# A change to a kernel

A Trainium2 kernel in raw Bass. Each change is traced through the code before it is run; then its result is given, and at the end why.

## The inputs

From the reference program:

~~~python
D_MODEL = 1024
BATCH = 1
SEQ = 512
DEPTH = 1
N_MIXERS = 2
N_ATTN_LAYERS = (DEPTH + N_MIXERS - 1) // N_MIXERS
N_FOURIER_LAYERS = DEPTH // N_MIXERS
N_DIFF_HEADS = 8
DIFF_HEAD_DIM = D_MODEL // N_DIFF_HEADS // 2
DIFF_V_DIM = 2 * DIFF_HEAD_DIM
Q_BLOCK = 128
N_FOURIER_GROUPS = 4
FOURIER_GROUP_DIM = D_MODEL // N_FOURIER_GROUPS
N_EXPERT_GROUPS = 4
EXPERTS_PER_GROUP = 4
N_EXPERTS = N_EXPERT_GROUPS * EXPERTS_PER_GROUP
EXPERT_TOP_K = 2
D_EXPERT = D_MODEL // 2
N_ADA = 6
ADA_INIT_SCALE = 0.5
EPS = 1e-6
DEPTH_2 = 2
N_ATTN_HEADS = 8
HEAD_DIM = D_MODEL // 16
ATTN_DIM = N_ATTN_HEADS * HEAD_DIM
FORGET_BIAS_MEAN = 3.0
POOL_WINDOWS = (2, 4, 8, 16)
N_POOL_GROUPS = len(POOL_WINDOWS)
POOL_GROUP_DIM = D_MODEL // 8
POOL_DIM = N_POOL_GROUPS * POOL_GROUP_DIM
EVEN_IN_DIM = 3 * ATTN_DIM + N_ATTN_HEADS + POOL_DIM
EVEN_MIX_DIM = ATTN_DIM + POOL_DIM
CONV_DIM = D_MODEL
CONV_WIDTH = 31
D_FF = 2816
FFN_CONV_WIDTH = 3
N_EVEN = (DEPTH_2 + 1) // 2
def setup_inputs(seed=0):
    out = dict(first_inputs(seed))
    for name, value in second_inputs(seed + 1).items():
        if name != "x":
            out[name + "_2"] = value
    return out
def setup_inputs(seed=0):
    import zlib
    import numpy as np
    out = dict(_drawn_inputs(seed))
    spreads = {}
    factors = {'norm_mix': 5.969,
     'norm_ffn': 4.306,
     'attn_lam_q1': 200.0,
     'attn_lam_k1': 53.16,
     'attn_lam_q2': 8.0,
     'attn_lam_k2': 8.0,
     'attn_subln': 6.316,
     'router_group_b': 8.0,
     'router_expert_b': 8.0,
     'even_q_norm_g_2': 6.118,
     'even_k_norm_g_2': 4.964,
     'odd_dw_b_2': 3.254,
     'odd_ln_b_2': 6.627,
     'ffn_conv_b_2': 3.172}
    for name, (base, spread) in spreads.items():
        noise = np.random.default_rng([zlib.crc32(name.encode()), seed]).standard_normal(out[name].shape)
        drawn = base * np.exp(spread * noise) if base else spread * noise
        out[name] = __import__('jax').numpy.asarray(drawn.astype(out[name].dtype))
    for name, factor in factors.items():
        out[name] = (out[name] * factor).astype(out[name].dtype)
    return out
~~~

## The kernel

This version passes the check below. Parts that the changes do not touch are left out, as marked.

~~~python
from contextlib import ExitStack
import concourse.bass as bass
from concourse import mybir
F32 = mybir.dt.float32
F32R = mybir.dt.float32r
I32 = mybir.dt.int32
U32 = mybir.dt.uint32
ALU = mybir.AluOpType
ACT = mybir.ActivationFunctionType
AX = mybir.AxisListType
P = 128
T = 512
NT = T // P
D = 1024
KC = D // P
H = 8
DH = 64
NE = 16
NG = 4
# ... lines 20 to 22 left out
FC = FF // P
WIN = (2, 4, 8, 16)
TAPS = 31
SLOTS = 4
AHEAD = 2
# ... lines 28 to 34 left out
LATE = 2
COPIES = 2 * NE - LATE
ZERO_AT = KC + 3
Y_ZEROED = 1 + 16 * 2 * NT
# ... lines 39 to 44 stand in the diff
POOL_TAPS = 9
SHIFTS = 4
GROUPS = P // 32
PE_SETS = 3
NEXT_SETS = 5
# ... lines 50 to 53 left out
SPLIT_AT = (4, 6)
# ... lines 55 to 67 left out
        self.at, self.n = {}, 0
# ... lines 69 to 74 left out
CONST = Cols([("eps", 1), ("eps2", 1), ("one", 1), ("pick", NT * P), ("ident", P), ("upto", P), ("before", P), ("dist", 2 * T - P), ("causal", P),
# ... lines 76 to 82 left out
class Stream:
    def __init__(self, sem, name, src, raw, hi, lo, loaded=None, before=0):
        self.src, self.raw, self.hi, self.lo = src, raw, hi, lo
        self.loaded = [sem(f"{name}_loaded{s}") for s in range(SLOTS)] if loaded is None else loaded
        self.before = before
        self.hi_done = sem(f"{name}_hi_done")
        self.lo_done = sem(f"{name}_lo_done")
        self.used = sem(f"{name}_used")
# ... lines 91 to 96 left out
    def split_hi(self, act, i, c):
        s = c % SLOTS
        act.wait_ge(self.loaded[s], i * 16 + (self.before + 16 * (c // SLOTS + 1)))
        act.wait_ge(self.used, i * SLOTS + (c + 1))
        act.activation(self.hi[:, s, :], self.raw[:, s, :], ACT.Copy).then_inc(self.hi_done, 1)
    def split_lo(self, dve, i, c):
        s = c % SLOTS
        dve.wait_ge(self.hi_done, i * SLOTS + (c + 1))
        dve.tensor_tensor(self.lo[:, s, :], self.raw[:, s, :], self.hi[:, s, :].bitcast(F32),
                          ALU.subtract).then_inc(self.lo_done, 1)
    def ready(self, pe, i, c):
        pe.wait_ge(self.lo_done, i * SLOTS + (SLOTS + c + 1))
    def multiplied(self, eng, i, c):
        eng.wait_ge(self.used, i * SLOTS + (SLOTS + c + 1))
    def parts(self, c, k, n=P):
        s = c % SLOTS
        return self.hi[:, s, k * n:(k + 1) * n], self.lo[:, s, k * n:(k + 1) * n]
class ExpertStream:
    def __init__(self, sem, src, ring, hi, lo, loaded):
        self.src, self.ring, self.hi, self.lo = src, ring, hi, lo
        self.loaded = loaded
        self.hi_done = sem("m_hi_done")
        self.lo_done = sem("m_lo_done")
        self.used = sem("m_used")
# ... lines 121 to 124 left out
    def split_hi(self, act, base, lap, c):
        loaded, before = self.loaded[c % RING]
        act.wait_ge(loaded, lap * 16 + (before + 16 * (c // RING + 1)))
        act.wait_ge(self.used, base + (c + 1))
        act.activation(self.hi[c % PARTS_M], self.ring[:, c % RING], ACT.Copy).then_inc(self.hi_done, 1)
    def split_lo(self, dve, base, c):
        dve.wait_ge(self.hi_done, base + (c + 1))
        dve.tensor_tensor(self.lo[c % PARTS_M], self.ring[:, c % RING], self.hi[c % PARTS_M].bitcast(F32),
                          ALU.subtract).then_inc(self.lo_done, 1)
    def ready(self, pe, base, c):
        pe.wait_ge(self.lo_done, base + (RING + c + 1))
    def multiplied(self, eng, base, c):
        eng.wait_ge(self.used, base + (PARTS_M + c + 1))
    def parts(self, c, k, n):
        return self.hi[c % PARTS_M][:, k * n:(k + 1) * n], self.lo[c % PARTS_M][:, k * n:(k + 1) * n]
def build(nc, a, out):
    ctx = ExitStack()
    with ctx:
        def sb(name, shape, dt=F32, stack=ctx):
            return stack.enter_context(nc.sbuf_tensor(name, shape, dt))
        def sem(name):
            return ctx.enter_context(nc.semaphore(name))
# ... lines 147 to 149 left out
        with ExitStack() as st:
            h_hi = sb("h_hi", [P, KC, T], F32R, stack=st)
# ... lines 152 to 156 left out
        with ExitStack() as st:
            tmp = sb("tmp", [P, 4, T], stack=st)
# ... lines 159 to 165 left out
        ones = sb("ones", [P, P])
# ... lines 167 to 170 left out
        scrap = sb("scrap", [P, 2])
        at_p = tmp
        junk = sb("junk", [P, 2, P])
        std, rstd = junk[:, 0], junk[:, 1]
# ... lines 175 to 206 left out
        with ExitStack() as st:
# ... lines 208 to 221 left out
            r_kept = const[:, CONST["before"].start:CONST["before"].start + T]
# ... lines 223 to 228 left out
        with ExitStack() as st:
            gv_hi = sb("gv_hi", [P, FC, T], F32R, stack=st)
            gv_lo = sb("gv_lo", [P, FC, T], F32R, stack=st)
        with ExitStack() as st:
            with ExitStack() as st2:
                act_out = sb("act_out", [P, KC, T], stack=st2)
            blocks = act_out[:].rearrange("p k (n c) -> p (k n) c", c=32)
            c_lo = sb("c_lo", [P, KC, T], F32R, stack=st)
            c_hi = sb("c_hi", [P, KC, T], F32R, stack=st)
            conv = sb("conv", [P, KC, T], stack=st)
            prod = sb("prod", [P, 4, T], stack=st)
            sig = sb("sig", [P, 2, T], stack=st)
            part = sb("part", [P, 2, T], stack=st)
            m_kept, d_mean, d_mean_sq, d_var = sig[:, 0], part[:, 1, 0:P], part[:, 1, P:2 * P], part[:, 1, 2 * P:3 * P]
            shifted = sb("shifted", [P, 2, GROUPS, SHIFTS * (LAST_SETS - 1) + T], stack=st)
            glu = sb("glu", [P, 2, TAPS - 1 + T], stack=st)
            taps_w = sb("taps_w", [P, 32 + GROUPS * (PE_SETS * (KC - 2) + NEXT_SETS + LAST_SETS)], stack=st)
        with ExitStack() as st:
            with ExitStack() as st2:
                e0_hi = sb("e0_hi", [P, KC, P], F32R, stack=st2)
                e0_lo = sb("e0_lo", [P, KC, P], F32R, stack=st2)
                sb("h_tok_at", [P, 2 * KC * P], stack=st2)
                h_tok = sb("h_tok", [P, NT, D], stack=st2)
# ... lines 252 to 296 left out
        ps = ctx.enter_context(nc.psum_tensor("ps", [P, 8, T], F32))
        SSQ, RB, FIRST = 7, 6, 4
# ... lines 299 to 324 left out
        def PR(name, i=0, w=None):
            s = PARAM[name]
            return param[:, s] if w is None else param[:, s.start + i:s.start + i + w]
        def PR_at(name, i, per=1, off=0):
            s = PARAM[name]
            at = i * per + (s.start + off)
            return param[:, at:at + 1] if isinstance(i, int) else param[:, bass.ds(at, 1)]
        sa = Stream(sem, "a", a["w_a"], raw, w_hi, w_lo)
        def sems(names):
            return [sem(n) for n in names.split()]
        in_const, in_x, in_x1, in_param, in_c = sems("in_const in_x in_x1 in_param in_c")
        in_ada = [sem(f"in_ada{f}") for f in range(KC)]
        in_late = [sem(f"in_late{s}") for s in range(SLOTS)]
        sb_ = Stream(sem, "b", a["w_b"], raw, w_hi, w_lo, in_late, 16 * KC)
        fetched = [sem(f"fetched{s}") for s in range(2)]
        sm = ExpertStream(sem, a["w_m"], ring, [w_hi[:, s] for s in range(SLOTS)] + [m_hi[:, s] for s in range(PARTS_M - SLOTS)],
# ... lines 341 to 345 left out
        late_done = sem("late_done")
        x_new, sq_done, sq_free = sems("x_new sq_done sq_free")
        std_done, rstd_done, rms_step, rb_done = sems("std_done rstd_done rms_step rb_done")
        t_done, hhi_done, hlo_done = sems("t_done hhi_done hlo_done")
# ... lines 350 to 357 left out
        route, route_sel, route_exp, rounds_done = sems("route route_sel route_exp rounds_done")
# ... lines 359 to 366 left out
        y_loaded = in_ada
        late_step, late_hi_done, late_lo_done, y_last_added = lam_step, std_split, route_sel, shift_done
        out_sem = sem("out_sem")
# ... lines 370 to 376 stand in the diff
        sel_done = sem("sel_done")
        c_stored, c_spread = in_c, y_loaded
        win_step, mix_step, mixed_done, pool_mm = sems("win_step mix_step mixed_done pool_mm")
# ... lines 380 to 384 left out
        z_done, r_kept_done = sems("z_done r_kept_done")
        pe_taps = sem("pe_taps")
        taps_in, blocks_done = w2_in, sel_done
        m_spread, d_squared, m_rows, d_new = g_tr, g_pt, g_nm, g_exp
        shifted_in = [sem(f"shifted_in{p}") for p in range(2)]
        sig_done, glu_done, dve_tap, prod_done, part_step, part_done, centred, ln_silu = sems(
            "sig_done glu_done dve_tap prod_done part_step part_done centred ln_silu")
        def shifted_rows(p, g, first, sets):
# ... lines 393 to 397 left out
        def _(sp):
# ... lines 399 to 428 left out
            sp.wait_ge(x_new, 1)
# ... lines 430 to 477 left out
            sp.wait_ge(x_new, 5 * KC)
            sp.dma_start(taps_w[:], a["taps_w"]).then_inc(taps_in, 16)
            def shift_rows_of(q, p, first, sets, groups=GROUPS):
                sp.wait_ge(glu_done, q + 3)
                for g in range(groups):
                    sp.dma_start(*shifted_rows(p, g, first, sets)).then_inc(shifted_in[p], 16)
# ... lines 484 to 498 left out
            for n, m in enumerate(LAST_FIRST):
                sp.wait_ge(x_new, 6 * KC + n + 1)
# ... lines 501 to 503 left out
        def _(act):
            norm = [0]
            def rms_square(n, j, k, ready=None, src=x, sem=x_new):
                if j == 0:
                    sqrt_table()
                if ready is not None:
                    act.wait_ge(sem, ready + j + 1)
                act.wait_ge(sq_free, KC * n + j + 1)
                act.activation(tmp[:, j % 4], src[:, k], ACT.Square).then_inc(sq_done, 1)
            def squares_of_both(ready):
                def plain(k):
                    act.wait_ge(x_new, ready + k + 1)
                    act.activation(a_hi[:, k], x[:, k], ACT.Copy, scale=gain_e[:, k:k + 1]).then_inc(plain_hi, 1)
                def square(k):
                    act.wait_ge(sq_free, KC * 2 + max(4, 2 * k - 2))
                    act.activation(tmp[:, k % 4], x[:, k], ACT.Square).then_inc(sq_done, 1)
# ... lines 520 to 525 left out
                sb_.split_hi(act, 0, 1)
                for k in range(KC // 2, KC):
                    square(k)
                sb_.split_hi(act, 0, 2)
# ... lines 530 to 535 stand in the diff
            def gained_hi(k, f, ready):
                act.wait_ge(x_new, ready + k + 1)
                act.activation(h_hi[:, k], x[:, k], ACT.Copy, scale=PR("ffn_norm", f * KC + k, 1)).then_inc(hhi_done, 1)
            def split_and_square(stream, i, c0, blocks, n, ready, done=0, behind=None, gain=None):
                for c in range(KC + 1):
                    if done <= c < blocks:
                        stream.split_hi(act, i, c0 + c + AHEAD)
                    if c:
                        if gain is not None:
                            gained_hi(c - 1, gain, ready)
                        rms_square(n, c - 1, c - 1, ready)
                    if behind is not None and c in behind:
                        behind[c]()
# ... lines 549 to 554 stand in the diff
                    if bias is None:
                        ins = act.activation(h_hi[:, k], tmp[:, k % 4], ACT.Copy)
                    else:
                        ins = act.activation(h_hi[:, k], tmp[:, k % 4], ACT.Identity, bias=bias(k))
                    ins.then_inc(hhi_done, 1)
                    if k in after:
                        sb_.split_hi(act, 0, after[k])
            act.wait_ge(ones_done, 1)
            act.activation(scrap[:, 1:2], ones[:, 0:1], ACT.Silu)
# ... lines 564 to 567 left out
            for k in range(KC):
# ... lines 569 to 571 left out
                act.activation(tmp[:, k % 4], x[:, k], ACT.Square).then_inc(sq_done, 1)
# ... lines 573 to 575 left out
            for k in range(KC):
                act.wait_ge(t_done, k + 1)
                act.activation(h_hi[:, k], tmp[:, k % 4], ACT.Identity, bias=mod[:, k:k + 1]).then_inc(hhi_done, 1)
                sa.split_hi(act, 0, k + 1)
            def stage_bias(h):
                if h >= 2:
                    act.wait_ge(s_free, NT * (h - 1))
                act.activation(hd_bias[:, h % 2], C("dist"), ACT.Copy, scale=C("slope", h, 1)).then_inc(hd_ready, 1)
# ... lines 584 to 589 left out
            for b in range(2 * NT):
# ... lines 591 to 595 left out
                act.activation(v[:, t, n * T:(n + 1) * T], ps[:, b], ACT.Copy).then_inc(v_out, 1)
# ... lines 597 to 602 left out
            def exps(g, half):
                act.wait_ge(nm_ready, g + 1)
                act.activation(at_p[:, g % 2 * 2 + half], at_p[:, g % 2 * 2 + half], ACT.Exp,
                               bias=at_nm[:, g % 2, half:half + 1],
# ... lines 607 to 624 left out
            def o_hi(h):
                act.wait_ge(o_tr, h + 1)
                act.activation(h_hi[:, h], ps[:, o_bank(h)], ACT.Copy, scale=subln[:, 0:1]).then_inc(hhi_done, 1)
            act.wait_ge(lam_mm, 1)
            act.activation(lam_exp[:], ps[:, RB, LAM_AT:LAM_AT + 2], ACT.Exp).then_inc(lam_e, 1)
# ... lines 630 to 665 left out
            def gain_diagonals():
                act.wait_ge(mod_done, KC + 1)
                for k in range(KC):
                    act.activation(gain_diag[k], C("ident"), ACT.Copy, scale=scale2[:, k:k + 1]).then_inc(gain_diag_done, 1)
# ... lines 670 to 686 left out
            for t in range(NT):
                act.wait_ge(h_turned, t + 1)
                act.activation(h_tok[:, t].rearrange("p (b c) -> p b c", b=2), ps[:, turned_at(t):turned_at(t) + 2], ACT.Copy,
                               scale=r_tok[:, t:t + 1]).then_inc(h_tok_done, 1)
# ... lines 691 to 777 left out
            def ln_qk(i, key):
                act.wait_ge(b_ms, 2 * i + key + 1)
                bank = SSQ if i else 2 + key
                act.activation(sq2[:, key], ps[:, bank], ACT.Ln, bias=C("eps")).then_inc(b_ln, 1)
            def exp_qk(i, key):
                act.wait_ge(b_ln, 2 * i + key + 1)
                act.activation(sq2[:, key], sq2[:, key], ACT.Exp, scale=-0.5).then_inc(b_rt, 1)
            def evict_u(i):
                sb_.multiplied(act, 0, U2 + 3 * i)
                act.activation(u2[:, i, 16:], ps[:, 1], ACT.Copy).then_inc(u2_done, 1)
            def pooled_hi(g):
                act.wait_ge(pool_mm, g + 1)
                act.activation(a_hi[:, NG + g], ps[:, SSQ], ACT.Copy, scale=PR("pool_scale", g, 1)).then_inc(hhi_done, 1)
            def first_neg_c():
                act.wait_ge(g_ck, 1)
                act.activation(nck[:, 0], ps[:, 0], ACT.Copy).then_inc(g_nck, 1)
# ... lines 794 to 805 left out
            def g_out_hi(both):
                i, q = both // NT, both % NT
                act.wait_ge(g_o, both + 1)
                act.activation(a_hi[:, i, q * P:(q + 1) * P], ps[:, RB, 0:P], ACT.Copy).then_inc(g_hi, 1)
            act.wait_ge(f_step, 2)
            act.activation(fl[:, 2], fl[:, 1], ACT.Exp, scale=-1.0).then_inc(f_exp, 1)
# ... lines 812 to 861 left out
            def ffn_act(f, n, t_at, i0, c0):
                rms_std(n)
                sb_.split_hi(act, i0, c0 + AHEAD)
                def up(it, first):
                    for c in range(SLOTS):
# ... lines 867 to 871 left out
                        act.activation(tmp[:, c], ps[:, c], ACT.Identity,
                                       scale=PR_at("ffn_w", it, 6, 3 * p + (f * 2 + val) * 3 * FC + 2),
                                       bias=PR_at("ffn_b", it, 2, p + (f * 2 + val) * FC)).then_inc(tap0, 1)
                        if val:
                            act.wait_ge(conv_done, it * 4 + (f * 2 * FC + 4 + c))
                            act.activation(tmp[:, c - 1], tmp[:, c - 1], ACT.Silu).then_inc(silu2, 1)
                            act.wait_ge(gv_done, it * 2 + (f * FC + p + 1))
                            at = slice(p, p + 1) if first else bass.ds(it * 2 + p, 1)
                            act.activation(gv_hi[:, at], tmp[:, c:c + 1], ACT.Copy).then_inc(ghi_done, 1)
# ... lines 881 to 883 left out
                last = FC if f == 0 else FC - AHEAD
                i1, c1 = i0 + 2 * FC // SLOTS, c0
                with act.Fori(0, FC // SLOTS) as it:
                    for c in range(SLOTS):
                        sb_.split_hi(act, it + i1, c1 + c + AHEAD)
# ... lines 889 to 898 stand in the diff
                        sb_.split_hi(act, 22, 2 + c + AHEAD)
                    if c % 2:
# ... lines 901 to 906 stand in the diff
                            for g in range(GROUPS // 2, GROUPS):
                                act.dma_start(*shifted_rows(p, g, 0, LAST_SETS)).then_inc(shifted_in[p], 16)
                            continue
                        act.wait_ge(glu_done, it * 2 + (2 + p + 1))
                        act.activation(part[:, p], glu[:, p, 0:T], ACT.Identity, bias=PR_at("dw_b", it, 2, p),
                                       scale=PR_at("dw_w", it, 2 * TAPS, p * TAPS)).then_inc(prod_done, 1)
                        for j in range(1, POOL_TAPS):
                            if j in SPLIT_AT:
                                sb_.split_hi(act, it + 22, 2 + c + 3 + SPLIT_AT.index(j))
                            n = p * (POOL_TAPS - 1) + j - 1
# ... lines 917 to 922 stand in the diff
            conv_act(KC // 2 - 1, False, True)
            sqrt_table()
            act.wait_ge(m_spread, GSTEPS + 1)
            act.activation(m_kept, ps[:, 0], ACT.Copy).then_inc(d_squared, 1)
            for j, k in enumerate(CENTRED):
# ... lines 928 to 936 left out
            act.activation(std, d_var, ACT.Sqrt, bias=C("eps")).then_inc(std_done, 1)
            sb_.split_hi(act, 26, 2 + AHEAD)
            for k in range(KC):
                act.wait_ge(t_done, 5 * KC + k + 1)
                act.activation(act_out[:, k], tmp[:, k % 4], ACT.Silu, bias=PR("ln_b", k, 1)).then_inc(ln_silu, 1)
                act.wait_ge(ln_silu, k + 1)
                act.activation(c_hi[:, k], act_out[:, k], ACT.Copy).then_inc(hhi_done, 1)
# ... lines 944 to 946 left out
        def _(pe):
            def rms_sum(n, k, src=None):
                pe.wait_ge(sq_done, KC * n + k + 1)
                sum_of(tmp[:, k % 4] if src is None else src[:, k], 0, k == 0, k == KC - 1, bank=sum_bank(n))
# ... lines 951 to 963 left out
            def spread(rows, bank, done=rb_done):
                for t in range(NT):
                    last = pe.matmul(ps[:, bank, t * P:(t + 1) * P], C("pick", t * P, P), rows, start=True, stop=True,
                                     skip_group_check=True)
                last.then_inc(done, 1)
# ... lines 969 to 971 left out
            def rms_sums(n, src=None, first=0):
                for k in range(first, KC):
                    if k == KC - 1:
                        unread(1)
                    rms_sum(n, k, src)
                unread(2)
                pe.wait_ge(rstd_done, n + 1)
                spread(rstd, RB)
                unread(4)
            def parts_made(k, at):
                pe.wait_ge(hlo_done, at + k + 1)
            def product(dst, w, k, first, last, src_hi=None, src_lo=None):
                hi, lo = w
                a_hi = h_hi[:, k] if src_hi is None else src_hi
                a_lo = h_lo[:, k] if src_lo is None else src_lo
                pe.matmul(dst, hi, a_hi, start=first, stop=False, skip_group_check=True)
                pe.matmul(dst, hi, a_lo, start=False, stop=False, skip_group_check=True)
                return pe.matmul(dst, lo, a_hi, start=False, stop=last, skip_group_check=True)
            def two_products(i, c, banks, at=None, stream=sb_, between=None, src=None):
                stream.ready(pe, i, c + 1)
                for k in range(KC):
                    if between is not None:
                        between(k)
                    if at is not None and at(k) is not None:
                        parts_made(k, at(k))
                    for n in range(2):
                        last = product(ps[:, banks + n], stream.parts(c + n, k), k, k == 0, k == KC - 1,
                                       *(() if src is None else (src[0][:, k], src[1][:, k])))
                        if k == KC - 1:
                            last.then_inc(stream.used, 1)
# ... lines 1002 to 1008 left out
            pe.sem_inc(sa.used, SLOTS)
# ... lines 1010 to 1013 left out
            pe.wait_ge(rstd_done, 1)
            spread(rstd, RB)
            for k in range(KC):
# ... lines 1017 to 1024 left out
                last.then_inc(sa.used, 1)
            def qk_part(c, bank, half):
# ... lines 1027 to 1032 left out
                if half:
                    last.then_inc(sa.used, 1)
# ... lines 1035 to 1396 left out
            def running_sum():
                pe.wait_ge(f_step, 4)
                first = True
                for t in range(NT):
                    for j in range(t + 1):
                        last = pe.matmul(ps[:, RB, (NT + t) * H:(NT + t + 1) * H], C("upto") if j == t else ones[:],
                                         fl[:, 4, j * H:(j + 1) * H], start=first, stop=(j == t), skip_group_check=True)
                        first = False
# ... lines 1405 to 1455 left out
            def out_part(m, k, last_k=False):
# ... lines 1457 to 1472 left out
                if last_k:
                    last.then_inc(sb_.used, 1)
# ... lines 1475 to 1521 left out
            def project(i, c0, x_at, norm, h_at=0):
                two_products(i, c0, 4, lambda k: h_at, src=(c_hi, c_lo))
                for m in range(2, KC):
                    sb_.ready(pe, i, c0 + m)
                    pe.wait_ge(x_new, x_at + m - 1)
                    for k in range(KC):
                        last = product(ps[:, 4 + m % 2], sb_.parts(c0 + m, k), k, k == 0, k == KC - 1, c_hi[:, k], c_lo[:, k])
                    last.then_inc(sb_.used, 1)
                    rms_three(norm, m - 2)
            def ffn_pe(f, n, h_at, i0, c0):
                def statistics(k):
# ... lines 1533 to 1535 left out
                    if k == KC - 1:
                        pe.wait_ge(rstd_done, n + 1)
                        spread(rstd, RB)
                def up(it, c):
# ... lines 1540 to 1543 left out
                    last.then_inc(sb_.used, 1)
                pe.wait_ge(conv_done, f * 2 * FC + 2)
                pe.wait_ge(x_new, (3 if f == 0 else 5) * KC + KC - 1)
# ... lines 1547 to 1553 left out
                for half in range(2):
                    if half:
                        pe.wait_ge(conv_done, 4 + (f + 1) * 2 * FC)
                    for c in range(2):
# ... lines 1558 to 1560 left out
                        for m in range(KC // 2 * (1 - half), KC // 2 * (2 - half)):
                            last = product(ps[:, m], sb_.parts(c0 + c, m), None, c == 0, False, gv_hi[:, c], gv_lo[:, c])
                        if half:
                            last.then_inc(sb_.used, 1)
                pe.wait_ge(glo_done, 2 + (f + 1) * FC)
                def down(i, c, k, first, last_k):
                    sb_.ready(pe, i, c)
                    for m in LAST_FIRST:
                        last = product(ps[:, m], sb_.parts(c, m), None, first, last_k, gv_hi[:, k], gv_lo[:, k])
                        if last_k and m != LAST_FIRST[-1]:
                            last.then_inc(down_done, 1)
                    last.then_inc(sb_.used, 1)
                for c in range(2, SLOTS):
                    down(i1, c0 + c, c, False, False)
                with pe.Fori(1, FC // SLOTS) as it:
                    for c in range(SLOTS):
                        down(it + i1, c0 + c, bass.ds(it * SLOTS + c, 1), False, False)
# ... lines 1578 to 1586 stand in the diff
                at = GROUPS * (PE_SETS * min(q, KC - 2) + (NEXT_SETS if q == KC - 1 else 0))
                pe.wait_ge(shifted_in[p], it * (16 * GROUPS) + 16 * GROUPS)
                pe.wait_ge(sq_done, q + (MEAN * KC - 1))
                pe.wait_ge(blocks_done, 1 + (2 if last else 1))
                for n in range(sets):
                    for g in range(GROUPS):
                        done = pe.matmul(ps[32 * g:32 * (g + 1), 4 + p], blocks[:, at + (g * sets + n)],
                                         shifted[:, p, g, SHIFTS * n:SHIFTS * n + T], start=(n == 0), stop=(n == sets - 1),
                                         skip_group_check=True, tile_position=(0, 32 * g))
# ... lines 1596 to 1607 stand in the diff
                    if c == 3:
                        taps(it, 0, it == KC // 2 - 1)
            pe.sem_inc(pe_taps, 2)
            chunk_pair(0, True)
            for it in range(1, KC // 2):
                chunk_pair(it, False)
            for k in range(KC - 1):
                rms_sum(MEAN, k, conv)
# ... lines 1616 to 1618 left out
            spread(rstd, 0, m_spread)
# ... lines 1620 to 1626 left out
            pe.wait_ge(rstd_done, MEAN + 1)
            spread(d_mean, 3)
            unread(1)
            pe.wait_ge(rstd_done, 8)
            spread(rstd, RB)
            unread(4)
            project(26, 2, 5 * KC, 8, 5 * KC + NG)
            ffn_pe(1, 8, 6 * KC + NG, 28, 2)
        @block.vector
        def _(dve):
# ... lines 1637 to 1643 stand in the diff
                def lo(k):
                    dve.wait_ge(hhi_done, h_at + k + 1)
                    if bias is None:
                        ins = dve.tensor_tensor(h_lo[:, k], tmp[:, k % 4], h_hi[:, k].bitcast(F32), ALU.subtract)
                    else:
                        ins = dve.scalar_tensor_tensor(out=h_lo[:, k], in0=tmp[:, k % 4], scalar=bias(k),
                                                       in1=h_hi[:, k].bitcast(F32), op0=ALU.add, op1=ALU.subtract)
                    ins.then_inc(hlo_done, 1)
                chunk(0)
                chunk(1)
                for k in range(KC):
                    lo(k)
# ... lines 1656 to 1662 stand in the diff
            for n in range(2):
                dve.tensor_tensor(lam_prod[0:DH, n:n + 1], PR("lam", 2 * n, 1)[0:DH], PR("lam", 2 * n + 1, 1)[0:DH],
                                  ALU.mult).then_inc(lam_step, 1)
            dve.tensor_scalar(subln[:], PR("subln"), 1.0 - LAM_INIT, None, ALU.mult).then_inc(lam_step, 1)
            def column(src, col):
                return dve.tensor_tensor_reduce(out=src, in0=src, in1=cond[:], scale=1.0, scalar=PR("ada_b", col, 1),
# ... lines 1669 to 1674 left out
            for k in range(KC):
# ... lines 1676 to 1679 left out
                dve.scalar_tensor_tensor(out=scale1[:, k:k + 1], in0=mod[:, KC + k:KC + k + 1], scalar=1.0,
                                         in1=PR("norm_mix", k, 1), op0=ALU.add, op1=ALU.mult).then_inc(mod_done, 1)
                if k == 0:
                    dve.wait_ge(rb_done, 1)
                    dve.tensor_copy(rb_kept[:], ps[:, RB]).then_inc(rb_copied, 1)
# ... lines 1685 to 1687 left out
                dve.scalar_tensor_tensor(out=tmp[:, k % 4], in0=x[:, k], scalar=scale1[:, k:k + 1], in1=rb_kept[:],
                                         op0=ALU.mult, op1=ALU.mult).then_inc(t_done, 1)
                sa.split_lo(dve, 0, k)
                dve.wait_ge(hhi_done, k + 1)
                dve.scalar_tensor_tensor(out=h_lo[:, k], in0=tmp[:, k % 4], scalar=mod[:, k:k + 1],
                                         in1=h_hi[:, k].bitcast(F32), op0=ALU.add, op1=ALU.subtract).then_inc(hlo_done, 1)
# ... lines 1694 to 1699 left out
            dve.tensor_tensor(neg_lam[:, 0:1], lam_exp[:, 1:2], lam_exp[:, 0:1], ALU.subtract).then_inc(lam_step, 1)
            dve.wait_ge(lam_step, 4)
            dve.tensor_scalar(neg_lam[:, 1:2], neg_lam[:, 0:1], LAM_INIT, None, ALU.subtract).then_inc(lam_step, 1)
# ... lines 1703 to 1746 left out
            def o_lo(h):
                dve.wait_ge(hhi_done, KC + h + 1)
# ... lines 1749 to 2048 left out
            gain = over(PR("norm_final"), 2, [P, KC, 32])
# ... lines 2050 to 2100 left out
            dve.tensor_tensor(fl[:, 0].rearrange("p (t h) -> p t h", t=NT),
                              ps[:, RB, 0:NT * H].rearrange("p (t h) -> p t h", t=NT),
                              over(PR("b_f"), 1, [P, NT, H]), ALU.add).then_inc(mix_step, 1)
# ... lines 2104 to 2109 left out
            dve.scalar_tensor_tensor(out=fl[:, 4], in0=fl[:, 0], scalar=0.0, in1=fl[:, 3], op0=ALU.min,
                                     op1=ALU.subtract).then_inc(f_step, 1)
            dve.wait_ge(f_mm, V_MM + 3)
            dve.tensor_copy(cq[:].rearrange("p t h -> p (t h)"), ps[:, RB, NT * H:2 * NT * H]).then_inc(f_step, 1)
            sb_.split_lo(dve, 0, Q2 + 4)
            dve.wait_ge(f_mm, V_MM + 4)
            dve.tensor_scalar(negc[0:H], ps[0:H, RB], -1.0, None, ALU.mult).then_inc(negc_done, 1)
            sb_.split_lo(dve, 0, Q2 + 5)
            def normed_qk(i, key):
                bank = 5 if key else 3 if i else SSQ
                gain = PR("k_norm") if key else gain_q[:, 0:1]
# ... lines 2121 to 2123 left out
            def mix(g):
# ... lines 2125 to 2127 left out
                dve.scalar_tensor_tensor(out=w[:, 32:], in0=w[:, 32:], scalar=1.0 / WIN[g],
                                         in1=u2[:, g, 32:], op0=ALU.mult, op1=ALU.subtract).then_inc(mix_step, 1)
                dve.wait_ge(mix_step, 2 * g + 3)
                dve.tensor_tensor(w[:, 16:32], fix16[:, g % 2], u2[:, g, 16:32], ALU.subtract).then_inc(mixed_done, 1)
            def pooled_lo(g):
                dve.wait_ge(hhi_done, 3 * KC + g + 1)
# ... lines 2134 to 2136 left out
            def g_biased(g):
# ... lines 2138 to 2152 left out
                dve.scalar_tensor_tensor(out=at_nm[:, g % 2, 0:1], in0=at_m[:, g % 2, 0:1], scalar=c, in1=c, op0=ALU.add,
                                         op1=ALU.subtract, reverse1=True).then_inc(g_nm, 1)
# ... lines 2155 to 2161 left out
            def g_out_lo(both):
                i, cols = both // NT, slice(both % NT * P, (both % NT + 1) * P)
                dve.wait_ge(g_hi, both + 1)
                dve.tensor_tensor(a_lo[:, i, cols], ps[:, RB, 0:P], a_hi[:, i, cols].bitcast(F32), ALU.subtract).then_inc(g_lo, 1)
# ... lines 2166 to 2195 left out
            def gained_lo(k, f, h_at):
                dve.wait_ge(hhi_done, h_at + k + 1)
                dve.scalar_tensor_tensor(out=h_lo[:, k], in0=x[:, k], scalar=PR("ffn_norm", f * KC + k, 1),
                                         in1=h_hi[:, k].bitcast(F32), op0=ALU.mult, op1=ALU.subtract).then_inc(hlo_done, 1)
            for m in range(KC):
                sb_.multiplied(dve, 0, OUT2 + m)
                dve.tensor_tensor(x[:, m], ps[:, OUT_BANKS[m]], x[:, m], ALU.add).then_inc(x_new, 1)
                if m < KC - AHEAD:
                    sb_.split_lo(dve, 0, OUT2 + SLOTS + m)
                gained_lo(m, 0, 3 * KC + NG)
            def add_projected(i, c0, done=0):
                for m in range(KC):
                    if m >= done:
                        sb_.split_lo(dve, i, c0 + m + AHEAD)
# ... lines 2210 to 2222 stand in the diff
                    dve.tensor_tensor(gv_lo[:, at], tmp[:, 2 * p + 1:2 * p + 2], gv_hi[:, at].bitcast(F32), ALU.subtract)\
                       .then_inc(glo_done, 1)
                def up(it, first):
                    for c in range(SLOTS):
                        p, val = c // 2, c % 2
                        sb_.multiplied(dve, it + i0, c0 + c)
                        dve.tensor_tensor(ps[:, c], ps[:, c], r_kept, ALU.mult).then_inc(z_done, 1)
                        if c or not first:
                            sb_.split_lo(dve, it + i0, c0 + c + AHEAD)
                        dve.wait_ge(tap0, it * 4 + (f * 2 * FC + c + 1))
                        for tap in (1, 0):
# ... lines 2234 to 2236 left out
                            dve.scalar_tensor_tensor(
                                out=tmp[:, c, back:], in0=ps[:, c, 0:T - back],
                                scalar=PR_at("ffn_w", it, 6, 3 * p + (f * 2 + val) * 3 * FC + tap),
                                in1=tmp[:, c, back:], op0=ALU.mult, op1=ALU.add).then_inc(tap1 if tap else conv_done, 1)
                        if val:
                            dve.wait_ge(silu2, it * 2 + (f * FC + p + 1))
                            dve.wait_ge(conv_done, it * 4 + (f * 2 * FC + 4 + c + 1))
                            dve.tensor_tensor(tmp[:, c], tmp[:, c - 1], tmp[:, c], ALU.mult).then_inc(gv_done, 1)
# ... lines 2245 to 2249 left out
                with dve.Fori(0, FC // SLOTS) as it:
                    for c in range(SLOTS):
                        sb_.split_lo(dve, it + i1, c1 + c + AHEAD)
                for c in range(FC // SLOTS * SLOTS, FC if f == 0 else FC - AHEAD):
                    sb_.split_lo(dve, i1, c1 + c + AHEAD)
                for n, m in enumerate(LAST_FIRST):
                    if n < KC - 1:
                        dve.wait_ge(down_done, f * (KC - 1) + n + 1)
# ... lines 2258 to 2263 stand in the diff
            dve.memset(glu[:, :, 0:TAPS - 1], 0.0).then_inc(glu_zero, 1)
            dve.wait_ge(glu_zero, 1 + 1)
# ... lines 2266 to 2273 stand in the diff
                q = it * 2 + p
                own, fresh = ps[:, 4 + p:5 + p], ps[:, RB:RB + 1]
                before = {}
# ... lines 2277 to 2292 left out
                dve.tensor_tensor(at(conv, q), at(conv, q), own, ALU.add).then_inc(sq_done, 1)
# ... lines 2294 to 2303 left out
            def less_mean(k, bank=0):
                dve.tensor_tensor(conv[:, k], conv[:, k], ps[:, bank], ALU.subtract).then_inc(centred, 1)
            def last_taps():
# ... lines 2307 to 2309 left out
                for n in range(LAST_TAPS):
# ... lines 2311 to 2318 left out
                    else:
                        ins = dve.tensor_scalar(acc, src, w, PR("dw_b", q, 1), ALU.mult, ALU.add)
                    ins.then_inc(dve_tap, 1)
                    if n == 1:
                        dve.wait_ge(sq_free, 4 + KC * MEAN + KC - 1)
                        dve.tensor_scalar(rstd, ps[:, SSQ, 0:P], 1.0 / (D - P), None, ALU.mult).then_inc(m_rows, 1)
# ... lines 2325 to 2329 left out
                dve.tensor_tensor(conv[:, q], conv[:, q], ps[:, 0], ALU.subtract).then_inc(dve_tap, 1)
                for k in range(POOL_CENTRES + 1, KC - 1):
                    less_mean(k)
                dve.wait_ge(dve_tap, before + LAST_TAPS + 2)
                dve.wait_ge(pe_taps, q + 3)
# ... lines 2335 to 2351 stand in the diff
                            taps_dve(it, 0)
                        elif not first:
                            taps_dve(it - 1, 1)
# ... lines 2355 to 2360 left out
            dve.tensor_scalar(d_mean, ps[:, SSQ, 0:P], 1.0 / D, None, ALU.mult).then_inc(rstd_done, 1)
            dve.wait_ge(rstd_done, MEAN + 1)
# ... lines 2363 to 2365 left out
            dve.scalar_tensor_tensor(out=d_var, in0=ps[:, 1, 0:P], scalar=1.0 / D, in1=d_mean_sq,
                                     op0=ALU.mult, op1=ALU.subtract).then_inc(m_rows, 1)
            rms_spread(7)
            dve.wait_ge(rb_done, MEAN + 1)
            for k in range(2):
                less_mean(k, 3)
            dve.wait_ge(rb_done, 8)
            for k in range(KC):
# ... lines 2374 to 2376 left out
                dve.scalar_tensor_tensor(out=tmp[:, k % 4], in0=conv[:, k], scalar=PR("ln_g", k, 1), in1=ps[:, RB],
                                         op0=ALU.mult, op1=ALU.mult).then_inc(t_done, 1)
                if k + 2 < KC:
                    less_mean(k + 2, 3)
                if k == 1:
                    dve.wait_ge(hhi_done, 5 * KC + NG + 1)
                    dve.tensor_tensor(c_lo[:, 0], act_out[:, 0], c_hi[:, 0].bitcast(F32), ALU.subtract).then_inc(hlo_done, 1)
# ... lines 2384 to 2387 left out
        def _(pool):
            def settle(slot):
                return pool.tensor_tensor(pool_carrier[:, slot:slot + 1], C("one"), C("one"), ALU.mult)
            def add_squares(n):
                total = squares_of(n)
                for j in range(1, SUMMED):
# ... lines 2394 to 2396 left out
                    pool.tensor_tensor(total, tmp[:, 0] if j == 1 else total, tmp[:, j % 4], ALU.add).then_inc(sq_free, 2 if j == 1 else 1)
# ... lines 2398 to 2400 left out
            pool.wait_ge(x_new, 1)
# ... lines 2402 to 2479 left out
                   .then_inc(win_step, 1)
            for g in range(NG):
                for d in range(g + 1):
# ... lines 2483 to 2488 stand in the diff
            pool.wait_ge(taps_in, 32 + 16)
            settle(2)
            n = GROUPS * PE_SETS * (KC - 2)
            for at, many in ((0, n), (n, GROUPS * (NEXT_SETS + LAST_SETS))):
                shape = [P, many, 32]
                pool.tensor_tensor(blocks[:, at:at + many], taps_w[:, 0:32].unsqueeze(1).broadcast_to(shape),
                                   taps_w[:, 32 + at:32 + at + many].unsqueeze(2).broadcast_to(shape), ALU.mult).then_inc(blocks_done, 1)
# ... lines 2496 to 2508 left out
            for k in range(POOL_CENTRES):
                pool.tensor_tensor(conv[:, k], conv[:, k], m_kept, ALU.subtract).then_inc(d_new, 1)
            for k in range(1, KC):
                pool.wait_ge(hlo_done, 5 * KC + NG + k)
                pool.wait_ge(hhi_done, 5 * KC + NG + k + 1)
                pool.tensor_tensor(c_lo[:, k], act_out[:, k], c_hi[:, k].bitcast(F32), ALU.subtract).then_inc(hlo_done, 1)
# ... lines 2515 to 2556 left out
def expert_blocks(gate, up, down):
# ... lines 2558 to 2560 left out
    order = [gu[0]]
# ... lines 2562 to 2625 left out
~~~

## The check

Each version is built for the chip and then run in the instruction-level simulator with its race detector on. The run must end, and the outputs must be finite and agree with the reference within bounds. A version can fail by a data race, a semaphore race, a deadlock, NaN or inf, wrong values, a read of memory that it has not written, or a refusal by the build. The simulator fills memory that was never written with NaN and refuses most reads of bytes that still belong to an earlier tile. The race detector takes semaphore waits and drains, with what follows from them, as order. Queue order serves between TensorE's matmuls and transposes, except in the row-tile case below; on another engine it does not order a compute instruction's write after an earlier compute instruction's read, whatever the distance. It also counts as data races, when nothing orders them, two engines on one PSUM bank and 32-partition quadrant, reads included; two matmuls from different row tiles of one tiling mode into one bank and quadrant; and two Pool instructions in which different Q7 cores both read or both write the same 16 partitions, the cores being counted from each operand's start partition. A wait on an engine's compute instruction covers its earlier compute instructions. Most reads of SBUF or PSUM bytes last written under another tensor's name are refused, padding included.

## Change 1, to the kernel above

~~~diff
--- before.py
+++ after.py
@@ -39,6 +39,8 @@
 FAR = 8192.0
 EPS = 1e-6
 BIG = 1e30
+SUMS_BEHIND = {1: (0, 1), 2: (2, 3), 4: (4, 5), 5: (6, 7)}
+LO_BEHIND = {3: (0, 1), 5: (2,), 6: (3,), 7: (4, 5, 6, 7)}
 LAST_FIRST = [KC - 1, KC - 2] + list(range(KC - 2))
 A_GROUPS = 32 // SLOTS
 STREAM_B = 180
@@ -370,7 +372,7 @@
         w2_in, b_sq, b_ms, b_ln, b_rt, qk_new = sems("w2_in b_sq b_ms b_ln b_rt qk_new")
         v2_done, zeroed, u2_done = sems("v2_done zeroed u2_done")
         wf_hi_done, f_mm, f_copied = lam_e, v_mm, cond_done
-        wf_done = sem("wf_done")
+        wf_done, conv_z = sem("wf_done"), route_exp
         plain_hi, plain_lo, r2_mm = o_scaled, o_tr, route_exp
         f_step, f_exp = sems("f_step f_exp")
         negc_done, glu_zero = ones_done, rb_copied
@@ -530,6 +532,8 @@
                 sb_.split_hi(act, 0, 3)
             def sqrt_table():
                 act.activation(scrap[:, 0:1], ones[:, 0:1], ACT.Sqrt)
+            def sigmoid_table():
+                act.activation(scrap[:, 0:1], ones[:, 0:1], ACT.Sigmoid)
             def rms_squares(n, ready=None, src=x, order=range(KC), sem=x_new):
                 for j, k in enumerate(order):
                     rms_square(n, j, k, ready, src, sem)
@@ -549,6 +553,9 @@
             def rms_std(n):
                 act.wait_ge(sq_free, 4 + KC * (n + 1))
                 act.activation(std, ps[:, sum_bank(n), 0:P], ACT.Sqrt, bias=C("eps"), scale=1.0 / D).then_inc(std_done, 1)
+            def hi_part(at, k):
+                act.wait_ge(t_done, at + k + 1)
+                act.activation(h_hi[:, k], tmp[:, k % 4], ACT.Copy).then_inc(hhi_done, 1)
             def hi_parts(at, bias=None, after={}):
                 for k in range(KC):
                     act.wait_ge(t_done, at + k + 1)
@@ -889,10 +896,15 @@
                 for c in range(FC // SLOTS * SLOTS, last):
                     sb_.split_hi(act, i1, c1 + c + AHEAD)
             ffn_act(0, 4, 3 * KC, 6, 0)
-            rms_squares(5, ready=4 * KC, order=LAST_FIRST)
+            for j, k in enumerate(LAST_FIRST):
+                act.wait_ge(x_new, 4 * KC + j + 1)
+                act.activation(c_lo[:, k], x[:, k], ACT.Copy, scale=PR("odd_norm", k, 1)).then_inc(plain_hi, 1)
+                rms_square(5, j, k)
             rms_std(5)
+            sigmoid_table()
             sb_.split_hi(act, 22, 2 + AHEAD)
-            hi_parts(4 * KC)
+            act.wait_ge(rb_done, 6)
+            act.activation(r_kept, ps[:, RB], ACT.Copy).then_inc(r_kept_done, 1)
             def conv_act(it, first, last=False):
                 for c in range(SLOTS):
                     if first and c == 1:
@@ -901,6 +913,8 @@
                         p = c // 2
                         sb_.multiplied(act, it + 22, 2 + c)
                         act.wait_ge(glu_done, it * 2 + (p + 1))
+                        if first:
+                            act.wait_ge(conv_z, 3 + 2 * p + 1)
                         act.activation(sig[:, p], ps[:, c], ACT.Sigmoid).then_inc(sig_done, 1)
                         if last and p:
                             act.wait_ge(glu_done, KC + 2)
@@ -917,6 +931,8 @@
                             act.wait_ge(part_step, it * (2 * POOL_TAPS - 2) + (n + 1))
                             act.activation(prod[:, n % 4], glu[:, p, j:j + T], ACT.Copy,
                                            scale=PR_at("dw_w", it, 2 * TAPS, p * TAPS + j)).then_inc(prod_done, 1)
+                            if first and p == 0:
+                                hi_part(4 * KC, j - 1)
             conv_act(0, True)
             with act.Fori(1, KC // 2 - 1) as it:
                 conv_act(it, False)
@@ -1578,9 +1594,19 @@
                 for c in range(FC // SLOTS * SLOTS, FC):
                     down(i1, c0 + c, c, False, c == FC - 1)
             ffn_pe(0, 4, 3 * KC + NG, 6, 0)
-            pe.wait_ge(x_new, 4 * KC + 2)
-            rms_sums(5)
-            pe.wait_ge(x_new, 5 * KC)
+            def first_pair():
+                sb_.ready(pe, 22, 3)
+                pe.wait_ge(x_new, 4 * KC + 4)
+                for n, k in enumerate(LAST_FIRST):
+                    pe.wait_ge(plain_lo, H + KC + n + 1)
+                    for c in range(2):
+                        last = product(ps[:, c], sb_.parts(2 + c, k), k, n == 0, n == KC - 1, c_lo[:, k], c_hi[:, k])
+                        if n == KC - 1:
+                            last.then_inc(sb_.used, 1)
+                    for j in SUMS_BEHIND[n] if n in SUMS_BEHIND else ():
+                        rms_sum(5, j)
+                pe.wait_ge(rstd_done, 6)
+                spread(rstd, RB)
             def taps(it, p, last=False):
                 q = it * 2 + p
                 sets = (NEXT_SETS, LAST_SETS)[p] if last else PE_SETS
@@ -1596,12 +1622,16 @@
                 done.then_inc(pe_taps, 1)
             def chunk_pair(it, first):
                 if first:
-                    two_products(22, 2, 0, lambda k: 4 * KC + NG)
+                    first_pair()
+                    pe.wait_ge(x_new, 5 * KC)
                 for c in range(2 if first else 0, SLOTS):
                     sb_.ready(pe, it + 22, 2 + c)
                     pe.wait_ge(glu_done, it * 2 + (c // 2 + 1))
                     for k in range(KC):
-                        last = product(ps[:, c], sb_.parts(2 + c, k), k, k == 0, k == KC - 1)
+                        if it == 1 and c == 0:
+                            parts_made(k, 4 * KC + NG)
+                        last = product(ps[:, c], sb_.parts(2 + c, k), k, k == 0, k == KC - 1,
+                                       *((c_lo[:, k], c_hi[:, k]) if first else ()))
                     last.then_inc(sb_.used, 1)
                     if c == 1:
                         taps(it - 1, 1)
@@ -1637,7 +1667,7 @@
             def rms_spread(n):
                 dve.wait_ge(std_done, n + 1 - (n > MEAN))
                 dve.reciprocal(rstd, std).then_inc(rstd_done, 1)
-            def normalise(h_at, gain, bias=None, after={}):
+            def normalise(h_at, gain, bias=None, after={}, i=0):
                 def chunk(k):
                     dve.scalar_tensor_tensor(out=tmp[:, k % 4], in0=x[:, k], scalar=gain(k), in1=ps[:, RB],
                                              op0=ALU.mult, op1=ALU.mult).then_inc(t_done, 1)
@@ -1656,7 +1686,7 @@
                     if k + 2 < KC:
                         chunk(k + 2)
                     if k in after:
-                        sb_.split_lo(dve, 0, after[k])
+                        sb_.split_lo(dve, i, after[k])
             dve.memset(ones[:], 1.0).then_inc(ones_done, 1)
             dve.sem_inc(sa.lo_done, SLOTS)
             dve.wait_ge(in_param, 32)
@@ -2210,13 +2240,17 @@
                     sb_.multiplied(dve, i, c0 + m)
                     dve.tensor_tensor(x[:, m], ps[:, 4 + m % 2], x[:, m], ALU.add).then_inc(x_new, 1)
                     gained_lo(m, 1, 6 * KC + NG)
+            def plain_part(j, k):
+                dve.wait_ge(plain_hi, H + KC + j + 1)
+                dve.scalar_tensor_tensor(out=c_hi[:, k], in0=x[:, k], scalar=PR("odd_norm", k, 1), in1=c_lo[:, k].bitcast(F32),
+                                         op0=ALU.mult, op1=ALU.subtract).then_inc(plain_lo, 1)
             def ffn_dve(f, n, h_at, i0, c0):
                 rms_spread(n)
                 sb_.split_lo(dve, i0, c0 + AHEAD)
                 dve.sem_inc(t_done, KC)
                 dve.wait_ge(rb_done, n + 1)
                 dve.tensor_copy(r_kept, ps[:, RB]).then_inc(r_kept_done, 1)
-                dve.wait_ge(r_kept_done, f + 1)
+                dve.wait_ge(r_kept_done, 2 * f + 1)
                 def lo_part(it, p):
                     dve.wait_ge(ghi_done, it * 2 + (f * FC + p + 1))
                     at = slice(p, p + 1) if isinstance(it, int) else bass.ds(it * 2 + p, 1)
@@ -2258,6 +2292,9 @@
                     else:
                         sb_.multiplied(dve, i1, c1 + FC - 1)
                     dve.tensor_tensor(x[:, m], ps[:, m], x[:, m], ALU.add).then_inc(x_new, 1)
+                    if f == 0:
+                        for j in LO_BEHIND[n] if n in LO_BEHIND else ():
+                            plain_part(j, LAST_FIRST[j])
             dve.sem_inc(conv_done, 4)
             dve.sem_inc(glo_done, 2)
             ffn_dve(0, 4, 3 * KC + NG, 6, 0)
@@ -2266,8 +2303,11 @@
             dve.sem_inc(glu_done, 2)
             rms_spread(5)
             sb_.split_lo(dve, 22, 2 + AHEAD)
-            dve.wait_ge(rb_done, 6)
-            normalise(4 * KC + NG, lambda k: PR("odd_norm", k, 1))
+            sb_.split_lo(dve, 22, 3 + AHEAD)
+            def scaled(c):
+                sb_.multiplied(dve, 22, 2 + (c | 1))
+                dve.tensor_tensor(ps[:, c], ps[:, c], r_kept, ALU.mult).then_inc(conv_z, 1)
+            dve.wait_ge(r_kept_done, 2)
             def at(ap, q):
                 return ap[:, q:q + 1] if isinstance(q, int) else ap[:, bass.ds(q, 1)]
             def taps_dve(it, p):
@@ -2335,17 +2375,18 @@
                 dve.tensor_tensor(conv[:, q], conv[:, q], ps[:, 5], ALU.add).then_inc(sq_done, 1)
             def conv_pair(it, first, last=False):
                 for c in range(SLOTS):
-                    if first and c == 1:
-                        sb_.split_lo(dve, 22, 2 + c + AHEAD)
                     if c % 2:
                         p = c // 2
                         q = it * 2 + p
+                        if first:
+                            scaled(c)
+                            scaled(c - 1)
+                            dve.wait_ge(conv_z, 3 + 2 * p + 2)
                         dve.wait_ge(sig_done, q + 1)
                         dve.wait_ge(part_done, q + 1)
                         dve.tensor_tensor(glu[:, p, TAPS - 1:], ps[:, c - 1], sig[:, p], ALU.mult).then_inc(glu_done, 1)
                         if first and p == 0:
-                            for n in range(2):
-                                sb_.split_lo(dve, 22, 2 + 4 + n)
+                            normalise(4 * KC + NG, lambda k: PR("odd_norm", k, 1), after={j: 2 + 4 + n for n, j in enumerate(SPLIT_AT)}, i=22)
                         if last and p:
                             next_taps()
                         elif p:
@@ -2483,6 +2524,7 @@
                     window(g, d)
             add_squares(4)
             pool.wait_ge(x_new, 5 * KC)
+            pool.wait_ge(plain_lo, H + 2 * KC)
             settle(0)
             pool.sem_inc(part_done, 2)
             pool.sem_inc(part_step, 4)
~~~

### Trace

1. The hunks, in order.
 - New constants SUMS_BEHIND and LO_BEHIND. `conv_z` is another name for `route_exp`. A `sigmoid_table` and a single-k `hi_part` are added.
 - ACT: for each k of LAST_FIRST it writes `c_lo[:, k]` (gained x, the high part, inc `plain_hi`), then squares; after `rms_std(5)` it copies bank RB to `r_kept`.
 - ACT: the first sigmoids wait on `conv_z`; `hi_part` runs behind the pool taps.
 - PE: `rms_sums(5)` becomes `first_pair` into banks 0 and 1, sums in between, then the spread; chunks 2 and 3 read c_lo and c_hi; `parts_made` moves to it == 1.
 - DVE: `normalise` takes `i`; `plain_part` writes `c_hi` (the low part, inc `plain_lo`); `r_kept_done` waits become 2f+1; `scaled` multiplies banks 0 to 3; the splits and `normalise` move.
 - Pool: one new wait, `plain_lo, H + 2 * KC`.

2. Semaphore counts. `plain_hi` and `plain_lo` stand at H + KC = 16 if the earlier use gave 8 + 8; the setting lines are left out. The new ones run 17 to 24, and the Pool wait of 24 is the last. For `conv_z` a base of 3 is taken, its lines being left out. DVE at c = 1 does `scaled(1)` (4) and `scaled(0)` (5), at c = 3 `scaled(3)` (6) and `scaled(2)` (7). ACT waits 4 and 6, DVE 5 and 7, so each sigmoid sees its own scaled bank. `r_kept_done` goes 1 (f = 0), 2 (ACT), 3 (f = 1), and the waits 1, 2 and 3 match.

3. Can squares, sums and parts lock each other? DVE adds n = 0..3, then makes parts 0 and 1. ACT reaches square 4, which needs sum 0. PE sums 0 and 1 behind n = 1, which needs part 1 only. Part 2 comes at n = 5 of DVE, part 3 at n = 6, and parts 4 to 7 at n = 7. Part 4 needs `plain_hi` of j = 4, issued before square 4 waits. Part 5 needs square 4, hence sum 0, already possible. Square 6 needs sum 2, behind PE n = 2, which needs part 2. Squares 6 and 7 need sums 2 and 3. PE sums 4 and 5 behind n = 4, and 6 and 7 behind n = 5. Every edge points backward, so there is no cycle.

4. Splits. DVE now does `split_lo(22, 5)` before its wait on `r_kept_done`. ACT issues `split_hi(22, 4)`, the `r_kept` copy, then `split_hi(22, 5)`. DVE issued `reciprocal` earlier, so PE can spread and ACT can copy; this closes. Chunks 6 and 7 are split by ACT at j = 4 and 6, and by `normalise` after k = 4 and 6. `hi_part` for k = 0..3 comes before split 6 in ACT order, k = 4 and 5 after it, and DVE reaches its split of 6 after `lo(4)`. No reverse dependence is left.

5. Banks. `first_pair` waits `x_new, 4 * KC + 4`, and LAST_FIRST is 7, 6, 0, 1, 2, ..., so DVE has read banks 7, 6, 0 and 1. Banks 2 and 3 are written after `x_new, 5 * KC`. RB is spread after bank 6 was read. This holds.

6. Does ACT's write of c_lo collide with `gv_hi`, whose stack was closed just before? c_lo and c_hi cover 0 to 32 KiB from that base, and gv_hi holds FC rows of 2 KiB. ACT's first write follows an x_new increment that follows `down_done` of the last k. PE's remaining matmuls then read only row FC - 1; with FC = 22, as the 17 + 22/4 chunk arithmetic fits, that row starts at 42 KiB. Earlier rows are done, since the Trainium skill on TensorE says matmuls complete in program order. Closed.

7. Who else owns c_lo's bytes? The allocation reads `with ExitStack() as st2: act_out = sb("act_out", [P, KC, T], stack=st2)`; st2 then closes, and the next tensor is `c_lo = sb("c_lo", [P, KC, T], F32R, stack=st)`. The shape is the same and so is the place: 16 KiB at the same base. And `blocks = act_out[:].rearrange(...)` is a view of those bytes, 128 blocks of 32 floats. In the old code c_lo was first written after the convolution, elementwise from `act_out[:, k]`, which fits an overlay.

8. When does Pool write `blocks`? After its new wait: `settle(0)`, two `sem_inc`s, `pool.wait_ge(taps_in, 32 + 16)`, `settle(2)`, then the loop. The first write covers n = 4 * 3 * 6 = 72 blocks, 2304 floats, which is c_lo for k = 0 to 3 and half of k = 4. The second starts at block 72 and covers the rest of k = 4 and rows above it.

9. Is any read of c_lo by PE ordered before those writes? Pool's waits are x_new 5 * KC (DVE adds), plain_lo 24 (DVE has read c_lo and written c_hi) and taps_in. The SP queue sends that DMA after `sp.wait_ge(x_new, 5 * KC)` only. None follows a PE instruction of `first_pair`. Plain_lo 24 even comes before PE's step n = 7, which waits for it, and that step reads c_lo[:, 5] for both chunks. Steps n = 2 to 6 read c_lo[:, 0] to [:, 4], and no completion of theirs reaches Pool.

10. Could the second pair be saved? `chunk_pair(0, True)` runs c = 2 and 3 with `c_lo[:, k], c_hi[:, k]`, 48 matmuls, after the rstd round trip and the spread. Pool needs only the taps DMA, roughly 2 us of fixed cost by the Trainium skill on DMA. `taps(0, 0)` waits `blocks_done` only after those products, so it orders blocks before taps, not the products before blocks. Pool therefore writes diagonal blocks over the high part of x while PE has still to read it. The `sb_.used` increments of these chunks are never waited on by Pool in the printed lines.

11. Rest: `h_hi` and `h_lo` for it ≥ 1 are made by `normalise`, and `parts_made(k, 4 * KC + NG)` at it == 1, c == 0 guards them. The old Pool write was safe because PE then read h_hi.

12. Forecast. The overlay of `blocks` on c_lo is certain on every schedule: Pool's tensor_tensor into act_out has no order against PE's reads of c_lo. The detector meets it at the first Pool block write or the PE read beside it. Reads of bytes renamed by act_out, or wrong values, would follow behind that. A data race is expected first.

Verdict before the run: it fails with a data race (chance of passing: 6 in 100).

### Result

The version failed with a data race.

~~~text
RaceCondition: Single-core race (core 0)
WRITE(act_out) without proper synchronization with prior op READ(c_lo) which is PE instruction #5285, but this WRITE is only synchronized with PE instructions through #5269.
Prior Instruction I-7142 :  PE Matmult out=[dt.float32@ps_set+512:[[4096, 128], [1, 512]]] in=[dt.float32r@c_lo_set+1024:[[4096, 128], [1, 512]], dt.float32r@w_lo_set+3328:[[4096, 128], [1, 128]]] start_tensor_calc=False stop_tensor_calc=False tile_size=(128, 128) tile_position=(0, 0) 
Current Instruction I-11769 :  PL TensorTensor out=[dt.float32@act_out_set:[[4096, 128], [1, 2304]]] in=[dt.float32@taps_w_set:[[148, 128], [0, 72], [1, 32]], dt.float32@taps_w_set+32:[[148, 128], [1, 72], [0, 32]]] op=AluOpType.mult  update:S[sel_done]++1
~~~

## Trying a fix

Steps 8 to 10 found it: PE #5285 reads c_lo+1024, row 2, into bank 1 (ps+512) at step n = 4 of first_pair; Pool's 2304-float act_out write is ordered only through #5269. Pool must wait for chunk 5, the last reader.

~~~diff
--- before.py
+++ after.py
@@ -2530,4 +2530,5 @@
             pool.sem_inc(part_step, 4)
             pool.wait_ge(taps_in, 32 + 16)
+            sb_.multiplied(pool, 22, 2 + SLOTS - 1)
             settle(2)
             n = GROUPS * PE_SETS * (KC - 2)
~~~

The wait is for used at 22 * 4 + 4 + 5 + 1 = 98, raised by the last product on c_lo, so both block writes follow every read. No cycle shows: ACT and DVE split chunks 4 and 5 before they need Pool's part steps, and taps(0, 0) waits for blocks_done after that product. No space or count changes. The main risk is a fault that the race hid, such as the base of conv_z or the moved normalise. Chance of passing: 77 in 100.

The patched version passed the check.

The pass confirms that the wait orders Pool's block writes after the reads of `c_lo` and that it closes no cycle; the patched version was not run on a chip. It cures the fault and keeps the whole change. It gives up Pool's building of `blocks` beside the products that read `c_lo`, those of chunks 4 and 5 among them. For the first block write the wait asks for slightly more than the fault needs: the products for k = 5 to 7 of chunk 5 read rows above that write, but `used` rises only at the end of a chunk.

## Why change 1 failed

A write into shared bytes must be ordered after the earlier reads made under the other name: `act_out`'s inner stack closes before `c_lo` is allocated. Before the change PE multiplied `h_hi` and `h_lo` here, and `c_lo` had no printed use until after the convolution. A chip would be harmed where Pool came first (not run): the Trainium skill's overview calls engines independent and unsynchronised access to the same memory a real hazard.

The trace in hindsight. The forecast was right. Step 7 found the overlay, step 8 the 72 blocks and 2304 floats, step 9 the missing order.

Step 9 is false in "None follows a PE instruction of `first_pair`", and "no completion of theirs reaches Pool" overstates it for n = 2. Plain_lo 24 needs `plain_hi` 24, which ACT issues after square 6, and by step 3 square 6 needs sum 2, which PE issues behind n = 2. So the reads of c_lo[:, 0] at n = 2 are ordered before Pool's write, while those of the later steps stay uncovered.

Step 12's "no order against PE's reads of c_lo" carries the same overstatement: it holds only for the reads after n = 2. Steps 2 and 6 rested on left-out lines: the `conv_z` base of 3 and FC = 22. Step 4 is false in "`hi_part` for k = 0..3 comes before split 6": at j = 4 ACT splits chunk 6 first and calls `hi_part` for k = 3 after it, so only k = 0 to 2 come before; its conclusion stands, and the patched version ran to its end. Step 11 is loose: `normalise` makes `h_lo`, while ACT's `hi_part` writes `h_hi` from the `tmp` that `normalise` fills.

To carry over. When a change gives an old buffer an earlier life, list every tensor and view allocated at the same bytes, and check that each later writer of those is ordered after the new readers, not only after the new writers, and that the new first write is ordered after the earlier uses of the bytes.
